# A change to a kernel

A Trainium2 kernel in Tile. Each change is traced through the code before it is run; then its result is given, and at the end why.

## The inputs

From the reference program:

~~~python
D_MODEL = 1024
BATCH = 1
SEQ = 2048
DEPTH = 1
D_MIX = D_MODEL
GLA_HEADS = 4
GLA_VW = D_MIX // 2
GLA_KW = GLA_VW // 2
GLA_DV = GLA_VW // GLA_HEADS
GLA_DK = GLA_KW // GLA_HEADS
GLA_GATE_RANK = 16
GLA_GATE_NORM = 16.0
GLA_CHUNK = 64
RWKV_VW = D_MIX - GLA_VW
RWKV_HEAD = 64
RWKV_HEADS = RWKV_VW // RWKV_HEAD
DECAY_LORA = 64
AAA_LORA = 64
GATE_LORA = 128
MV_LORA = 32
GN_EPS = 64e-5
D_FF = 128 * ((8 * D_MODEL // 3 + 127) // 128)
CONV_W = 3
NORM_EPS = 1e-6
N_MOD = 6
GLA_COLS = 2 * GLA_KW + 2 * GLA_VW + GLA_GATE_RANK
RWKV_COLS = 3 * RWKV_VW + DECAY_LORA + AAA_LORA + GATE_LORA
IN_COLS = GLA_COLS + RWKV_COLS
kernel_name = 'hybrid_gla_rwkv7_convffn_adaln'
_first_inputs = setup_inputs
_narrow_inputs = setup_inputs
~~~

The reference program's inputs, by name, type and shape:

~~~text
x: float32 [1, 2048, 1024]
c: float32 [1, 1024]
ada_w: float32 [1, 1024, 6144]
ada_b: float32 [1, 6144]
norm_mix_g: float32 [1, 1024]
w_in: float32 [1, 1024, 3344]
w_in_vres: float32 [0, 1024, 32]
gla_gk_up: float32 [1, 16, 256]
gla_gk_b: float32 [1, 256]
gla_norm_g: float32 [1, 128]
rwkv_mu: float32 [1, 1792]
rwkv_mu_vres: float32 [0, 32]
w_lora_up: float32 [1, 64, 512]
w0: float32 [1, 512]
a_lora_up: float32 [1, 64, 512]
a0: float32 [1, 512]
g_lora_up: float32 [1, 128, 512]
v_lora_up: float32 [0, 32, 512]
v0: float32 [0, 512]
k_k: float32 [1, 512]
k_a: float32 [1, 512]
r_k: float32 [1, 8, 64]
gn_g: float32 [1, 512]
gn_b: float32 [1, 512]
w_out: float32 [1, 1024, 1024]
norm_ffn_g: float32 [1, 1024]
ffn_up: float32 [1, 1024, 5632]
ffn_conv_w: float32 [1, 3, 5632]
ffn_conv_b: float32 [1, 5632]
ffn_down: float32 [1, 2816, 1024]
final_g: float32 [1024]
~~~

## The kernel

This version passes the check below. Parts that the changes do not touch are left out, as marked.

~~~python
from contextlib import ExitStack
import numpy as np
import concourse.bass as bass
import concourse.tile as tile
from concourse import mybir
from concourse._compat import with_exitstack
F32 = mybir.dt.float32
F32R = mybir.dt.float32r
BF16 = mybir.dt.bfloat16
U32 = mybir.dt.uint32
AF = mybir.ActivationFunctionType
ALU = mybir.AluOpType
P = 128
D = 1024
KT = 8
NB = 512
CQ = 128
NC_ = 2
NH = 22
DFF = 2816
EPS = 1e-6
GN_EPS = 64e-5
DECAY = float(np.exp(-0.5))
TQ, TK, TV, TG, TZ, TR, TRK, TRV, TWA, TPG = 0, 2, 4, 8, 12, 13, 17, 21, 25, 26
NPROJ = 27
_CL = {}
# ... lines 27 to 31 left out
NCST = _off
def constants():
    c = np.zeros((P, NCST), np.float32)
    def put(name, a):
        o, w = _CL[name]
        a = np.asarray(a, np.float32).reshape(a.shape[0], -1)
        assert a.shape[1] == w
        c[:a.shape[0], o:o + w] = a
    i = np.arange(P)
    j64 = np.arange(64)
    same = (i[:, None] // 64) == (i[None, :] // 64)
    put("ident", np.eye(P))
    put("m64", np.broadcast_to(np.arange(256) % 64 > 0, (P, 256)))
    put("bones", same)
    put("cen", np.eye(P) - same / 64.0)
    put("strict", (i[:, None] % 64) < j64[None, :])
    put("incl", (i[:, None] % 64) <= j64[None, :])
    put("half", np.stack([(i % 32) < 16, (i % 32) >= 16], 1))
    put("inv", ((i % 32) < 16)[:, None] & (np.arange(32)[None, :] >= 16))
    ind = np.zeros((P, 4, 8))
    for j in range(4):
        ind[:64, j, 2 * j] = 1
        ind[64:, j, 2 * j + 1] = 1
    put("ind", ind)
    jj = (i % 64)[:, None]
    ii = j64[None, :]
    ms = [((jj // (2 * s)) == (ii // (2 * s))) & (jj % (2 * s) < s) & (ii % (2 * s) >= s) for s in (32, 16, 8, 4, 2, 1)]
    ms.append(jj == ii)
    put("glam", np.stack(ms, 1))
    t = i[:, None]
    p = i[None, :]
    w = [t > p]
    for s in (64, 32, 16, 8, 4, 2, 1):
        ref = (p // (2 * s)) * 2 * s + s - 1
        left = p % (2 * s) < s
        w.append(np.where(left, (t > p) & (t <= ref), (t > ref) & (t <= p)))
    w.append(t <= p)
    put("wlev", np.stack(w, 1))
    return c
_VL = {}
_off = 0
for _n, _w in (("ada_b", 48), ("norm_mix_g", 8), ("norm_ffn_g", 8), ("gla_norm_g", 1), ("mu", 14),
               ("w0", 4), ("a0", 4), ("k_k", 4), ("k_a", 4), ("r_k", 4), ("gn_g", 4), ("gn_b", 4),
               ("conv_w", 132), ("conv_b", 44), ("final_g", 8), ("zone", 1)):
    _VL[_n] = (_off, _w)
    _off += _w
NVEC = _off
@with_exitstack
def hybrid_kernel(ctx, tc, x, cst, vec, c_row, ada_t, w_in, w_first, w_z, gk_up, wa_up, g_up,
                  w_out, ffn_up, ffn_down, out, T=2048):
    nc = tc.nc
    NBLK = T // NB
    V = nc.vector
    A = nc.scalar
    G = nc.gpsimd
    PE = nc.tensor
    const = ctx.enter_context(tc.tile_pool(name="const", bufs=1))
    dram = ctx.enter_context(tc.tile_pool(name="dram", bufs=1, space=bass.MemoryType.DRAM))
    ph1 = ExitStack()
    psum_s = ctx.enter_context(tc.tile_pool(name="psum_s", bufs=2, space=bass.MemoryType.PSUM))
    pools = {"psum": ph1.enter_context(tc.tile_pool(name="psum1", bufs=2, space=bass.MemoryType.PSUM)), "g": 2}
    def transpose(out, in_):
        PE.transpose(out=out, in_=in_, identity=ident)
    def gbank():
        return pools["psum"].tile([P, 512], F32, name="g_bank", tag="g", bufs=pools["g"])
    def bank(tag):
        own = tag in ("rs", "rj")
        return (psum_s if own else pools["psum"]).tile([P, 512], F32, name=tag + "_bank", tag=tag, bufs=1 if own else 2)
    vt = const.tile([P, NVEC], F32, name="vt")
    nc.sync.dma_start(out=vt, in_=vec)
    def vcol(name, k=0, n=1):
        o, w = _VL[name]
        return vt[:, o + k:o + k + n]
    c0 = _CL["wlev"][0]
    ct = const.tile([P, c0], F32, name="ct")
    def cc(name):
        o, w = _CL[name]
        return ct[:, o:o + w]
    ident = cc("ident")
    mhalf = const.tile([P, 8], F32, name="mhalf")
    V.memset(mhalf, -0.5)
    proj = [[None] * NPROJ for _ in range(NBLK)]
    groups = ((TQ, 2), (TK, 2), (TV, 4), (TG, 4), (TZ, 1), (TR, 4), (TRK, 4), (TRV, 4), (TWA, 1), (TPG, 1))
    pd = [{t0: dram.tile([P, n, NB], F32, name=f"proj_{b}_{t0}") for t0, n in groups} for b in range(NBLK)]
    mixd = [dram.tile([P, 8, NB], F32, name=f"mix_{b}") for b in range(NBLK)]
    x2d = [dram.tile([P, KT, NB], F32, name=f"x2_{b}") for b in range(NBLK)]
    mod = const.tile([P, 48], F32, name="mod")
    rn2 = const.tile([P, NBLK, 4], F32, name="rn2")
    ones1 = const.tile([P, 1], F32, name="ones1")
    V.memset(ones1, 1.0)
    cl = ph1.enter_context(tc.tile_pool(name="cl", bufs=1))
    pools["w"] = ph1.enter_context(tc.tile_pool(name="wp1", bufs=2))
    pools["np"], pools["nst"], pools["nhl"], pools["nev"] = 2, 5, 3, 2
    pools["h"] = ph1.enter_context(tc.tile_pool(name="hp1", bufs=1))
    pools["hb"] = 9
    split_n = [0]
    class Weights:
        def __init__(self, src, split=True, cols=1024):
            n = pools["np"]
            step = 1024 // n
            self.step = step
            self.st, self.hi, self.lo = [], [], []
            for i in range((cols + step - 1) // step):
                w = min(step, cols - i * step)
                t = pools["w"].tile([P, step], F32, name="w_st", tag="wst", bufs=pools["nst"])
                nc.sync.dma_start(out=t[:, 0:w], in_=src[:, i * step:i * step + w])
                self.st.append(t)
                if split:
                    hi = pools["w"].tile([P, step], F32R, name="w_hi", tag="whi", bufs=pools["nhl"])
                    lo = pools["w"].tile([P, step], F32R, name="w_lo", tag="wlo", bufs=pools["nhl"])
                    A.copy(out=hi[:, 0:w], in_=t[:, 0:w])
                    split_n[0] += 1
                    eng = G if split_n[0] % 3 == 0 else V
                    eng.tensor_tensor(out=lo[:, 0:w], in0=t[:, 0:w], in1=hi[:, 0:w].bitcast(F32), op=ALU.subtract)
                    self.hi.append(hi)
                    self.lo.append(lo)
        def cut(self, which, a, n):
            i = a // self.step
            return which[i][:, a - i * self.step:a - i * self.step + n]
        def pair(self, a, n):
            return self.cut(self.hi, a, n), self.cut(self.lo, a, n)
    QB, VB, ON_POOL = 1, 1, (6, 7)
    acc2 = const.tile([P, 96], F32, name="ada_acc")
    def ada_dot(ft):
        ws = Weights(ada_t[ft], split=False).st
        for i in range(2):
            V.scalar_tensor_tensor(out=ws[i], in0=ws[i], scalar=0.5, in1=scr[:, i * NB:(i + 1) * NB], op0=ALU.mult, op1=ALU.mult,
                                   accum_out=acc2[:, i * 48 + ft:i * 48 + ft + 1])
    def ada_rest():
        for ft in range(16, 48):
            ada_dot(ft)
            yield
        V.tensor_tensor(out=mod[:, 16:48], in0=acc2[:, 16:48], in1=acc2[:, 64:96], op=ALU.add)
        V.tensor_tensor(out=mod[:, 16:48], in0=mod[:, 16:48], in1=vcol("ada_b", 16, 32), op=ALU.add)
        V.scalar_tensor_tensor(out=mod[:, 32:40], in0=mod[:, 32:40], scalar=1.0, in1=vcol("norm_ffn_g", 0, 8), op0=ALU.add, op1=ALU.mult)
    def sum_tok(sums):
        ps = gbank()
        for t in range(4):
            PE.matmul(out=ps[:, t:t + 1], lhsT=sums[:, t * P:(t + 1) * P], rhs=ones1, start=True, stop=True)
        return ps
    def rstd_tok(r, ps):
        V.tensor_scalar(out=r, in0=ps[:, 0:4], scalar1=1.0 / D, scalar2=EPS, op0=ALU.mult, op1=ALU.add)
        G.tensor_tensor(out=r, in0=r, in1=mhalf[:, 0:4], op=ALU.pow)
    def spread(np_, r):
        ps = gbank()
        for t in range(4):
            PE.matmul(out=ps[:, t * P:(t + 1) * P], lhsT=r[:, t:t + 1].broadcast_to([P, P]), rhs=ident, start=True, stop=True)
        rb = np_.tile([P, NB], F32, name="rbc", tag="ns", bufs=1)
        A.copy(out=rb, in_=ps)
        return rb
    def add_square(np_, acc, src, first, eng):
        if first:
            A.activation(out=acc, in_=src, func=AF.Square)
        else:
            sq = np_.tile([P, NB], F32, name="x_sq", tag="sq", bufs=1)
            A.activation(out=sq, in_=src, func=AF.Square)
            eng.tensor_tensor(out=acc, in0=acc, in1=sq, op=ALU.add)
    def modulate(np_, src, rb, at, ks, h):
        for k in ks:
            hi, lo = hpair()
            h.append((hi, lo))
            xk = np_.tile([P, NB], F32, name="x_k", tag="xt", bufs=2)
            nc.sync.dma_start(out=xk, in_=src(k))
            V.scalar_tensor_tensor(out=xk, in0=xk, scalar=mod[:, at + 8 + k:at + 9 + k], in1=rb, op0=ALU.mult, op1=ALU.mult)
            A.activation(out=hi, in_=xk, func=AF.Identity, bias=mod[:, at + k:at + k + 1])
            V.scalar_tensor_tensor(out=lo, in0=xk, scalar=mod[:, at + k:at + k + 1], in1=hi.bitcast(F32), op0=ALU.add, op1=ALU.subtract)
    def gemm3(ps, w, h):
        for k in range(KT):
            wh, wl = w.pair(k * P, P)
            hi, lo = h[k]
            PE.matmul(out=ps, lhsT=wh, rhs=hi, start=k == 0, stop=False)
            PE.matmul(out=ps, lhsT=wh, rhs=lo, start=False, stop=False)
            PE.matmul(out=ps, lhsT=wl, rhs=hi, start=False, stop=k == KT - 1)
    ap = ph1.enter_context(tc.tile_pool(name="ap", bufs=2))
    carry = const.tile([P, 14], F32, name="carry")
    G.memset(carry, 0.0)
    omu = const.tile([P, 14], F32, name="omu")
    V.tensor_scalar(out=omu, in0=vcol("mu", 0, 14), scalar1=-1.0, scalar2=1.0, op0=ALU.mult, op1=ALU.add)
    def dst_of(b, t):
        for t0, n in groups:
            if t0 <= t < t0 + n:
                return pd[b][t0][:, t - t0, :]
    def hpair():
        hi = pools["h"].tile([P, NB], F32R, name="h_hi", tag="hhi", bufs=pools["hb"])
        lo = pools["h"].tile([P, NB], F32R, name="h_lo", tag="hlo", bufs=pools["hb"])
        return hi, lo
    ahead = {}
    EXTRA = pools["hb"] - KT
    def stats_a(b):
        src = lambda k: x[k, :, b * NB:(b + 1) * NB]
        acc = ap.tile([P, NB], F32, name="x_ss", tag="ns", bufs=1)
        for k in range(KT):
            xk = ap.tile([P, NB], F32, name="x_k", tag="xt", bufs=2)
            nc.sync.dma_start(out=xk, in_=src(k))
            add_square(ap, acc, xk, k == 0, G)
        r = const.tile([P, 4], F32, name=f"rn1_{b}")
        rstd_tok(r, sum_tok(acc))
        return r
    def stage_a(b, ks):
        src = lambda k: x[k, :, b * NB:(b + 1) * NB]
        if ks[0] == 0:
            ahead[b] = (spread(ap, ahead[b]), [])
        modulate(ap, src, ahead[b][0], 0, ks, ahead[b][1])
    def evacuate(b, t, ps):
        ev = ap.tile([P, NB], F32, name="ev", tag="ev", bufs=pools["nev"])
        if t < TZ:
            A.activation(out=ev, in_=ps, func=AF.Copy, scale=0.125 if t < TK else 1.0)
        else:
            m = t - TR
            A.activation(out=ev, in_=ps, func=AF.Copy, scale=omu[:, m:m + 1])
            V.scalar_tensor_tensor(out=ev[:, 1:NB], in0=ps[:, 0:NB - 1], scalar=vcol("mu", m), in1=ev[:, 1:NB], op0=ALU.mult, op1=ALU.add)
            G.tensor_tensor(out=ev[:, 0:1], in0=ev[:, 0:1], in1=carry[:, m:m + 1], op=ALU.add)
            A.activation(out=carry[:, m:m + 1], in_=ps[:, NB - 1:NB], func=AF.Copy, scale=vcol("mu", m))
        nc.sync.dma_start(out=dst_of(b, t), in_=ev)
    def stage_b(b):
        h = ahead.pop(b)[1]
        order = [TZ] + [t for t in range(8 if b == 0 else 0, TZ)] + [TWA, TPG] + [TR + i for i in range(12)]
        for i_, t in enumerate(order):
            if b + 1 < NBLK:
                if i_ == len(order) - 15:
                    ahead[b + 1] = stats_a(b + 1)
                if i_ == len(order) - 7:
                    stage_a(b + 1, range(0, EXTRA))
                if i_ == len(order) - 1:
                    stage_a(b + 1, range(EXTRA, KT))
            if t == TZ:
                ps = gbank()
                w = Weights(w_z, split=False, cols=KT * 32)
                for i in range(2):
                    for p_ in range(2):
                        for j in range(4):
                            k = 4 * i + j
                            PE.matmul(out=ps[32 * j:32 * j + 32], lhsT=w.cut(w.st, k * 32, 32), rhs=h[k][p_].bitcast(F32),
                                      start=i == 0 and p_ == 0, stop=i == 1 and p_ == 1)
                ev = ap.tile([P, NB], F32, name="ev", tag="ev", bufs=pools["nev"])
                A.activation(out=ev, in_=ps, func=AF.Identity, bias=vcol("zone"))
                nc.sync.dma_start(out=pd[b][TZ][:, 0, :], in_=ev)
                yield
                continue
            ps = gbank()
            gemm3(ps, Weights(w_in[t if t < TZ else t - 1]), h)
            evacuate(b, t, ps)
            yield
    filler, lag = [None], [500]
    def fill(n=1):
        at = tc.cur_priority
        tc.cur_priority = at + lag[0]
        for _ in range(n):
            if filler[0] is not None and next(filler[0], "end") == "end":
                filler[0] = None
        tc.cur_priority = at
    def stage_d(b):
        h = []
        for k in range(KT):
            hi, lo = hpair()
            h.append((hi, lo))
            m = ap.tile([P, NB], F32, name="mx", tag="ev", bufs=pools["nev"])
            nc.sync.dma_start(out=m, in_=mixd[b][:, k, :])
            A.copy(out=hi, in_=m)
            V.tensor_tensor(out=lo, in0=m, in1=hi.bitcast(F32), op=ALU.subtract)
        acc = ap.tile([P, NB], F32, name="x_ss", tag="ns", bufs=1)
        for ft in range(KT):
            ps = gbank()
            gemm3(ps, Weights(w_out[ft]), h)
            xr = ap.tile([P, NB], F32, name="xr", tag="xt", bufs=2)
            nc.sync.dma_start(out=xr, in_=x[ft, :, b * NB:(b + 1) * NB])
            V.scalar_tensor_tensor(out=xr, in0=ps, scalar=mod[:, 16 + ft:17 + ft], in1=xr, op0=ALU.mult, op1=ALU.add)
            add_square(ap, acc, xr, ft == 0, G)
            nc.sync.dma_start(out=x2d[b][:, ft, :], in_=xr)
            yield
        rstd_tok(rn2[:, b], sum_tok(acc))
    cp = ph1.enter_context(tc.tile_pool(name="cp", bufs=1))
    cg = ph1.enter_context(tc.tile_pool(name="cg", bufs=1))
    late = ("rw_sv", "rw_uv", "rw_yq", "s_tmp", "hn_rkrj", "yf0", "yf1", "p1s", "g_up_sb", "rw_v", "rw_pg", "rw_bv", "rw_ec",
            "rw_rbk", "rw_t", "rw_bkt", "rw_mab", "rw_y16", "rw_x32", "rw_z32")
    def ctile(shape, dt, name, tag=None, bufs=1):
        tag = tag or name
        early = tag.startswith("gl_") or tag in ("wlev", "gk_up_sb", "qz", "atf", "atd0", "atd1", "sc_row")
        return (cl if tag in late else cg if early else cp).tile(shape, dt, name=name, tag=tag, bufs=bufs)
    def cst1(shape, name, src=None, dt=F32):
        t = ctile(shape, dt, name)
        if src is not None:
            nc.sync.dma_start(out=t, in_=src)
        return t
    slots = (("rw_bk", 1), ("rw_rbk", 2), ("rw_rbk", 2), ("gl_vg", VB))
    scr = ctile([P, D], F32, name="sc_row")
    nc.sync.dma_start(out=scr, in_=c_row.broadcast_to([P, D]))
    x0 = []
    for i in range(4):
        t_ = ctile([P, 2, NB], F32, name="x0", tag=slots[i][0], bufs=slots[i][1])
        nc.sync.dma_start(out=t_, in_=x[2 * i:2 * i + 2, :, 0:NB].rearrange("k p t -> p k t"))
        x0.append(t_)
    nc.sync.dma_start(out=ct, in_=cst[:, 0:c0])
    th = ctile([P, D], F32, name="sc_th", tag="gl_d", bufs=2)
    A.activation(out=th, in_=scr, func=AF.Tanh, scale=0.5)
    V.scalar_tensor_tensor(out=scr, in0=th, scalar=1.0, in1=scr, op0=ALU.add, op1=ALU.mult)
    ss = ap.tile([P, NB], F32, name="x_ss", tag="ns", bufs=1)
    for i in range(4):
        sq = ctile([P, 2, NB], F32, name="x0_sq", tag="rw_t", bufs=2)
        A.activation(out=sq, in_=x0[i], func=AF.Square)
        if i == 0:
            V.tensor_tensor(out=ss, in0=sq[:, 0], in1=sq[:, 1], op=ALU.add)
        else:
            for j in range(2):
                V.tensor_tensor(out=ss, in0=ss, in1=sq[:, j], op=ALU.add)
    r0 = const.tile([P, 4], F32, name="rn1_0")
    rstd_tok(r0, sum_tok(ss))
    rb = spread(ap, r0)
    b1 = const.tile([P, 8], F32, name="ada_b1")
    V.tensor_scalar(out=b1, in0=vcol("ada_b", 8, 8), scalar1=1.0, scalar2=None, op0=ALU.add)
    banks = [gbank(), gbank()] + [bank(t_) for t_ in ("gl", "gl", "rp", "rp", "rs", "rj")]
    h0 = []
    for k in range(KT):
        for ft in (8 + k, k):
            w = ctile([P, D], F32, name="ada_st", tag=("gl_d", "rw_t")[k % 2], bufs=2)
            nc.sync.dma_start(out=w, in_=ada_t[ft])
            V.scalar_tensor_tensor(out=w, in0=w, scalar=0.5, in1=scr, op0=ALU.mult, op1=ALU.mult, accum_out=acc2[:, ft:ft + 1])
        V.tensor_scalar(out=mod[:, 8 + k:9 + k], in0=acc2[:, 8 + k:9 + k], scalar1=b1[:, k:k + 1], scalar2=vcol("norm_mix_g", k), op0=ALU.add, op1=ALU.mult)
        V.tensor_tensor(out=mod[:, k:k + 1], in0=acc2[:, k:k + 1], in1=vcol("ada_b", k), op=ALU.add)
        xk = x0[k // 2][:, k % 2]
        G.tensor_tensor(out=xk, in0=xk, in1=rb, op=ALU.mult)
        hi, lo = hpair()
        A.activation(out=hi, in_=xk, func=AF.Identity, scale=mod[:, 8 + k:9 + k], bias=mod[:, k:k + 1])
        A.activation(out=xk, in_=xk, func=AF.Identity, scale=mod[:, 8 + k:9 + k], bias=mod[:, k:k + 1])
        V.tensor_tensor(out=lo, in0=xk, in1=hi.bitcast(F32), op=ALU.subtract)
        h0.append((hi, lo))
        w = Weights(w_first[k])
        for j in range(8):
            wh, wl = w.pair(j * P, P)
            PE.matmul(out=banks[j], lhsT=wh, rhs=hi, start=k == 0, stop=False)
            PE.matmul(out=banks[j], lhsT=wh, rhs=lo, start=False, stop=False)
            PE.matmul(out=banks[j], lhsT=wl, rhs=hi, start=False, stop=k == KT - 1)
    for i, t in enumerate((TQ, TK, TV, TV + 2)):
        t_ = ctile([P, 2, NB], F32, name="p0", tag=slots[i][0], bufs=slots[i][1])
        for j in range(2):
            A.activation(out=t_[:, j], in_=banks[2 * i + j], func=AF.Copy, scale=0.125 if t == TQ else 1.0)
        dst = pd[0][min(t, TV)]
        nc.sync.dma_start(out=dst[:, t - min(t, TV):t - min(t, TV) + 2], in_=t_)
    ahead[0] = (rb, h0)
    wa_up = cst1([P, 512], "wa_up", wa_up)
    g_up_sb = cst1([P, 512], "g_up_sb", g_up)
    gk_up_sb = cst1([P, 256], "gk_up_sb", gk_up)
    wlev = cst1([P, 1152], "wlev", dt=F32R)
    for i_ in range(3):
        wtmp = ap.tile([P, 384], F32, name="wtmp", tag="ev", bufs=pools["nev"])
        nc.sync.dma_start(out=wtmp, in_=cst[:, c0 + i_ * 384:c0 + (i_ + 1) * 384])
        A.copy(out=wlev[:, i_ * 384:(i_ + 1) * 384], in_=wtmp)
    w0h = cst1([P, 4], "w0h")
    V.tensor_scalar(out=w0h, in0=vcol("w0", 0, 4), scalar1=0.5, scalar2=None, op0=ALU.mult)
    a0h = cst1([P, 4], "a0h")
    V.tensor_scalar(out=a0h, in0=vcol("a0", 0, 4), scalar1=0.5, scalar2=None, op0=ALU.mult)
    kah = cst1([P, 8], "kah")
    V.tensor_scalar(out=kah[:, 0:4], in0=vcol("k_a", 0, 4), scalar1=0.5, scalar2=None, op0=ALU.mult)
    V.tensor_scalar(out=kah[:, 4:8], in0=vcol("k_a", 0, 4), scalar1=-0.5, scalar2=1.0, op0=ALU.mult, op1=ALU.add)
    gng_h = cst1([P, 1], "gng_h")
    V.tensor_scalar(out=gng_h, in0=vcol("gla_norm_g"), scalar1=0.5, scalar2=None, op0=ALU.mult)
    yfs = [cst1([P, NC_, 4, 64], f"yf{i}") for i in range(2)]
    p1s = cst1([P, 2, 4, 64], "p1s")
# ... lines 390 to 401 left out
    def gla(b, ch):
# ... lines 403 to 411 left out
        ps = bank("gl")
        PE.matmul(out=ps[:, 0:256], lhsT=z, rhs=gk_up_sb, start=True, stop=True)
        ga = ctile([P, 256], F32, name="gl_ga", tag="gl_ga")
        A.activation(out=ga, in_=ps[:, 0:256], func=AF.Abs)
        A.activation(out=ga, in_=ga, func=AF.Exp, scale=-1.0)
        A.activation(out=ga, in_=ga, func=AF.Ln, bias=1.0)
        V.scalar_tensor_tensor(out=ga, in0=ps[:, 0:256], scalar=0.0, in1=ga, op0=ALU.min, op1=ALU.subtract)
        gh = ctile([P, 2, 256], F32R, name="gl_gh", tag="gl_gh")
        A.copy(out=gh[:, 0], in_=ga)
        V.tensor_tensor(out=gh[:, 1], in0=ga, in1=gh[:, 0].bitcast(F32), op=ALU.subtract)
# ... lines 422 to 426 left out
        A.copy(out=vtk, in_=vps.rearrange("p (h d) -> p h d", h=4))
# ... lines 428 to 500 left out
        G.tensor_scalar(out=rn, in0=rn, scalar1=1.0 / 128.0, scalar2=EPS, op0=ALU.mult, op1=ALU.add)
        G.tensor_tensor(out=rn, in0=rn, in1=mhalf[:, 0:4], op=ALU.pow)
        V.tensor_tensor(out=osb, in0=opv, in1=rn.unsqueeze(2).broadcast_to([P, 4, P]), op=ALU.mult)
# ... lines 504 to 507 left out
        A.activation(out=osq, in_=vg[:, 1], func=AF.Tanh, scale=0.5)
        V.scalar_tensor_tensor(out=osq, in0=osq, scalar=1.0, in1=vg[:, 1], op0=ALU.add, op1=ALU.mult)
        V.scalar_tensor_tensor(out=osq, in0=xpv, scalar=gng_h[:, 0:1], in1=osq, op0=ALU.mult, op1=ALU.mult)
        nc.sync.dma_start(out=mixd[b][:, 0:4, cs], in_=osq)
    def qp(name, tag=None):
        return ctile([P, 4, CQ], F32, name=name, tag=tag or name, bufs=1)
    def head_norm(sq, tag, pre):
        ps = bank(tag)
# ... lines 516 to 519 left out
        G.tensor_tensor(out=rk, in0=rk, in1=mhalf, op=ALU.pow)
        rx = ctile([P, 8, 64], F32, name="hn_rx", tag="rw_e" if tag == "rp" else "s_tmp", bufs=1)
        A.copy(out=rx, in_=rk.unsqueeze(2).broadcast_to([P, 8, 64]))
# ... lines 523 to 528 left out
    def rwkv_p(b, q, n):
        cs = slice(q * CQ, (q + 1) * CQ)
        K, R = qp("rw_k"), qp("rw_r")
        VV = ctile([P, 4, CQ], F32, name="rw_v", tag="rw_v", bufs=2)
# ... lines 533 to 540 left out
        A.activation(out=wa[0:64], in_=wa[0:64], func=AF.Tanh)
# ... lines 542 to 549 left out
        G.tensor_scalar(out=lw, in0=lw, scalar1=-0.5 * DECAY, scalar2=-0.5 * DECAY, op0=ALU.mult, op1=ALU.add)
# ... lines 551 to 553 left out
        G.tensor_scalar(out=an, in0=an, scalar1=-0.5, scalar2=-0.5, op0=ALU.mult, op1=ALU.add)
# ... lines 555 to 567 left out
        A.activation(out=e65[:, :, :, 1:65], in_=lw.rearrange("p j (c t) -> p j c t", t=64), func=AF.Exp)
        A.activation(out=lw, in_=lw, func=AF.Exp, scale=-1.0)
        eiv = lw.rearrange("p j (c t) -> p j c t", t=64)
        V.tensor_copy(out=ec, in_=e65[:, :, :, 64])
        V.tensor_tensor(out=kp_, in0=kp_, in1=K, op=ALU.mult)
        G.tensor_tensor(out=an, in0=an, in1=kk, op=ALU.mult)
# ... lines 574 to 577 left out
        T_ = ctile([P, NC_, 4, 3, 64], F32, name="rw_t", tag="rw_t", bufs=2)
# ... lines 579 to 581 left out
        V.tensor_tensor(out=tv[:, 2], in0=rc, in1=e65[:, :, :, 1:65], op=ALU.mult)
# ... lines 583 to 604 left out
        md = dram.tile([2, 8, 4 * 1040], F32, name="inv_a", tag="inv_a", bufs=2)
# ... lines 606 to 616 left out
        ps = bank("rp")
# ... lines 618 to 620 left out
        V.tensor_tensor(out=bv, in0=pv, in1=VV, op=ALU.mult)
# ... lines 622 to 631 left out
    def rwkv_i(p):
# ... lines 633 to 640 left out
        yld = dram.tile([2, 8, 4, 16, 16], F32, name="inv_y", tag="inv_y", bufs=2)
# ... lines 642 to 653 left out
        V.transpose(out=flat(x32), in_=flat(z32))
        ps = bank("rj")
        pv = ps.rearrange("p (a t) -> p a t", t=32)
        for a_ in range(8):
# ... lines 658 to 661 left out
        A.copy(out=qm, in_=pv[:, 0:8])
        ps = bank("rj")
        pv = ps.rearrange("p (a t) -> p a t", t=32)
        for a_ in range(8):
# ... lines 666 to 668 left out
        V.copy_predicated(out=z32, mask=inv_m, data=pv[:, 0:8])
        V.transpose(out=flat(x32), in_=flat(z32))
# ... lines 671 to 676 left out
        ps = bank("rj")
        pv = ps.rearrange("p (a t) -> p a t", t=32)
        for a_ in range(8):
# ... lines 680 to 686 left out
        ps = bank("rj")
        pv = ps.rearrange("p (a t) -> p a t", t=32)
        for a_ in range(8):
# ... lines 690 to 696 left out
    def values(n, c):
        VV = parts[n]["VV"]
        if "sv" not in state:
            state["sv"] = ctile([P, 2, 4, 64], F32, name="rw_sv", tag="rw_sv", bufs=2)
            G.memset(state["sv"][0:64, 0], 0.0)
            G.memset(state["sv"][64:128, 1], 0.0)
        sv = state["sv"]
        uv = ctile([P, 2, 4, 64], F32, name="rw_uv", tag="rw_uv", bufs=2)
        ps = bank("rj")
        pv = ps.rearrange("p (h d) -> p h d", h=8)
        for h in range(4):
# ... lines 708 to 710 left out
        for t_ in (sv, uv):
            A.copy(out=t_[64:128, 0], in_=pv[64:128, 0:4])
            A.copy(out=t_[0:64, 1], in_=pv[0:64, 0:4])
        state["uv"] = uv
    def rwkv_s(n):
# ... lines 716 to 721 left out
        for c in range(NC_):
            sv, uv = state["sv"], state["uv"]
            ps = bank("rs")
            pv = ps.rearrange("p (h d) -> p h d", h=8)
            for h in range(4):
                for par in range(2):
                    PE.matmul(out=pv[par * 64:par * 64 + 64, h, :], lhsT=T_[:, c, h, par, :], rhs=sv[:, par, h, :], start=True, stop=True)
            for par in range(2):
                r = slice(par * 64, par * 64 + 64)
                A.copy(out=p1s[r, par], in_=pv[r, 0:4])
            ps = bank("rs")
            pv = ps.rearrange("p (h d) -> p h d", h=8)
            for h in range(4):
                for par in range(2):
                    PE.matmul(out=pv[par * 64:par * 64 + 64, h, :], lhsT=yf[:, c, h, :], rhs=p1s[:, par, h, :], start=True, stop=True)
            for par in range(2):
                r = slice(par * 64, par * 64 + 64)
                A.copy(out=uv[r, par], in_=pv[r, 0:4])
            fill()
            ps = bank("rs")
            pv = ps.rearrange("p (h d) -> p h d", h=8)
            for h in range(4):
# ... lines 744 to 750 left out
            state["sv"] = svn
            nn, nc_ = (n, 1) if c == 0 else (n + 1, 0)
            if nn < len(units):
                values(nn, nc_)
            ps = bank("rs")
            pv = ps.rearrange("p (h d) -> p h d", h=8)
            for h in range(4):
                for par in range(2):
                    r = slice(par * 64, par * 64 + 64)
                    PE.matmul(out=pv[r, h, :], lhsT=sv[r, par, h, :], rhs=T_[r, c, h, 2, :], start=h == 0, stop=False)
            for h in range(4):
                for par in range(2):
                    r = slice(par * 64, par * 64 + 64)
                    PE.matmul(out=pv[r, h, :], lhsT=uv[:, par, h, :], rhs=rbk[:, c, par, h, :], start=False, stop=h == 3)
            A.copy(out=yq[:, :, c * 64:(c + 1) * 64], in_=pv[:, 0:4])
        if n % 4 != 3:
            rwkv_j(parts[n + 1], n + 1)
        ysq = ctile([P, 4, CQ], F32, name="rw_ysq", tag="s_tmp", bufs=1)
        A.activation(out=ysq, in_=yq, func=AF.Square)
        nx = head_norm(ysq, "rj", lambda o, i: V.tensor_scalar(out=o, in0=i, scalar1=1.0 / 64.0, scalar2=GN_EPS, op0=ALU.mult, op1=ALU.add))
        for j in range(4):
            V.scalar_tensor_tensor(out=yq[:, j], in0=yq[:, j], scalar=vcol("gn_g", j), in1=nx[:, j], op0=ALU.mult, op1=ALU.mult)
            V.scalar_tensor_tensor(out=yq[:, j], in0=yq[:, j], scalar=vcol("gn_b", j), in1=bv[:, j], op0=ALU.add, op1=ALU.add)
        A.activation(out=pg, in_=pg, func=AF.Tanh, scale=0.5)
        G.tensor_scalar(out=pg, in0=pg, scalar1=0.5, scalar2=0.5, op0=ALU.mult, op1=ALU.add)
        ps = bank("rj")
        pv = ps.rearrange("p (j t) -> p j t", j=4)
        for j in range(4):
            PE.matmul(out=pv[:, j, :], lhsT=g_up_sb[:, j * P:(j + 1) * P], rhs=pg, start=True, stop=True)
        V.tensor_tensor(out=yq, in0=pv, in1=yq, op=ALU.mult)
        nc.sync.dma_start(out=mixd[b][:, 4:8, cs], in_=yq)
        if n % 4 == 3 and n + 1 < len(units):
            rwkv_j(parts[n + 1], n + 1)
    filler[0] = stage_b(0)
    fill(100)
    rest = ada_rest()
    units = [(b, q) for b in range(NBLK) for q in range(4)]
    nu = len(units)
    parts = {}
    def spare():
        for b in range(NBLK - 1):
            yield from stage_d(b)
    def boundary(n):
        if n % 4 == 0:
            if n > 0:
                fill(100)
            nb = n // 4 + 1
            if nb == NBLK:
                lag[0] = 2000
            filler[0] = stage_b(nb) if nb < NBLK else spare()
    def prepare(n):
        parts[n] = rwkv_p(*units[n], n)
        rwkv_i(parts[n])
        for _ in range(ADA_N):
            next(rest, None)
    ADA_N = 3
    boundary(0)
    prepare(0)
    rwkv_j(parts[0], 0)
    prepare(1)
    gla(*units[0])
    gla(*units[1])
    for n in range(nu):
        if n + 2 < nu:
            boundary(n + 2)
        rwkv_s(n)
        parts.pop(n)
        if n + 2 < nu:
            prepare(n + 2)
# ... lines 820 to 823 left out
    HB = 2
    pools["psum"] = ctx.enter_context(tc.tile_pool(name="psum2", bufs=6, space=bass.MemoryType.PSUM, reuse_waits="tile"))
    pools["g"] = 6
    lp = ctx.enter_context(tc.tile_pool(name="lp", bufs=1, reuse_waits="tile"))
    ep = ctx.enter_context(tc.tile_pool(name="ep", bufs=2, reuse_waits="tile"))
    pools["w"] = ctx.enter_context(tc.tile_pool(name="wp2", bufs=2, reuse_waits="tile"))
    pools["np"], pools["nst"], pools["nhl"], pools["nev"] = 1, 2, 3, 2
    hps = [ctx.enter_context(tc.tile_pool(name=f"hp2{i}", bufs=8, reuse_waits="tile")) for i in range(2)]
    pools["hb"] = 8
    ap = ctx.enter_context(tc.tile_pool(name="np2", bufs=2, reuse_waits="tile"))
    ccar = lp.tile([P, 2 * NH, 2], F32, name="ccar", bufs=1)
    G.memset(ccar, 0.0)
    o_cw, _ = _VL["conv_w"]
    def conv_tile(t, hs):
        w = Weights(ffn_up[t])
        cvs = []
        for h in hs:
            ps = gbank()
            gemm3(ps, w, h)
            ub = ep.tile([P, NB + 2], F32, name="ub", tag="ub")
            G.tensor_copy(out=ub[:, 0:2], in_=ccar[:, t])
            A.copy(out=ub[:, 2:NB + 2], in_=ps)
            cv = ep.tile([P, NB], F32, name="cv", tag="cv", bufs=4)
            A.activation(out=cv, in_=ps, func=AF.Identity, scale=vt[:, o_cw + 88 + t:o_cw + 89 + t], bias=vcol("conv_b", t))
            V.scalar_tensor_tensor(out=cv, in0=ub[:, 1:NB + 1], scalar=vt[:, o_cw + 44 + t:o_cw + 45 + t], in1=cv, op0=ALU.mult, op1=ALU.add)
            V.scalar_tensor_tensor(out=cv, in0=ub[:, 0:NB], scalar=vt[:, o_cw + t:o_cw + t + 1], in1=cv, op0=ALU.mult, op1=ALU.add)
            G.tensor_copy(out=ccar[:, t], in_=ub[:, NB:NB + 2])
            cvs.append(cv)
        return cvs
    def stage_h(b):
        h = []
        pools["h"] = hps[1 - b % 2]
        modulate(ap, lambda k: x2d[b][:, k, :], spread(ap, rn2[:, b]), 24, range(KT), h)
        return h
    kgroups = ((0, 5), (5, 10), (10, 14), (14, 18), (18, 22))
    def stage_e(e, hs):
        bs_ = range(e * HB, (e + 1) * HB)
        acc = [[lp.tile([P, NB], F32, name="acc", tag="acc", bufs=8 * HB) for _ in range(KT)] for _ in bs_]
        sums = [lp.tile([P, NB], F32, name="x_ss", tag="fs", bufs=HB) for _ in bs_]
        nxt = []
        for k0, k1 in kgroups:
            hid = []
            for j in range(k0, k1):
                cgs = conv_tile(j, hs)
                cvs = conv_tile(NH + j, hs)
                hid.append([])
                for cg, cv in zip(cgs, cvs):
                    th = ep.tile([P, NB], F32, name="th", tag="th")
                    A.activation(out=th, in_=cg, func=AF.Tanh, scale=0.5)
                    V.scalar_tensor_tensor(out=th, in0=th, scalar=1.0, in1=cg, op0=ALU.add, op1=ALU.mult)
                    V.scalar_tensor_tensor(out=th, in0=th, scalar=0.5, in1=cv, op0=ALU.mult, op1=ALU.mult)
                    pl, sfx, nb_ = (ep, "a", 3 * HB) if j - k0 < 3 else (lp, "b", 2 * HB)
                    hh = pl.tile([P, NB], F32R, name="hh", tag="hh" + sfx, bufs=nb_)
                    hl = pl.tile([P, NB], F32R, name="hl", tag="hl" + sfx, bufs=nb_)
                    A.copy(out=hh, in_=th)
                    V.tensor_tensor(out=hl, in0=th, in1=hh.bitcast(F32), op=ALU.subtract)
                    hid[-1].append((hh, hl))
            n = k1 - k0
            last = k1 == NH
            if last and (e + 1) * HB < NBLK:
                pools["h"] = hps[0]
                for _ in stage_d(NBLK - 1):
                    pass
                nxt = [stage_h(b) for b in range((e + 1) * HB, (e + 2) * HB)]
            for ft in range(KT):
                w = Weights(ffn_down[ft][:, k0 * P:k1 * P], cols=n * P)
                for i, b in enumerate(bs_):
                    ps = gbank()
                    for j in range(n):
                        wh, wl = w.pair(j * P, P)
                        hh, hl = hid[j][i]
                        PE.matmul(out=ps, lhsT=wh, rhs=hh, start=j == 0, stop=False)
                        PE.matmul(out=ps, lhsT=wh, rhs=hl, start=False, stop=False)
                        PE.matmul(out=ps, lhsT=wl, rhs=hh, start=False, stop=j == n - 1)
                    a_ = acc[i][ft]
                    if k0 == 0:
                        nc.sync.dma_start(out=a_, in_=x2d[b][:, ft, :])
                    V.scalar_tensor_tensor(out=a_, in0=ps, scalar=mod[:, 40 + ft:41 + ft], in1=a_, op0=ALU.mult, op1=ALU.add)
                    if last:
                        add_square(ap, sums[i], a_, ft == 0, V)
        for i, b in enumerate(bs_):
            r = ep.tile([P, 4], F32, name="rn3", tag="rn3", bufs=2)
            rstd_tok(r, sum_tok(sums[i]))
            rb = spread(ap, r)
            for ft in range(KT):
                a_ = acc[i][ft]
                V.scalar_tensor_tensor(out=a_, in0=a_, scalar=vcol("final_g", ft), in1=rb, op0=ALU.mult, op1=ALU.mult)
                nc.sync.dma_start(out=out[ft, :, b * NB:(b + 1) * NB], in_=a_)
        return nxt
    hs = [stage_h(b) for b in range(HB)]
    for e in range(NBLK // HB):
        hs = stage_e(e, hs)
def layout(inputs):
    f = lambda n: np.asarray(inputs[n])
    ca = np.ascontiguousarray
    def fm(v):
        return np.asarray(v).reshape(-1, P).T
    def col_tiles(w):
        k, n = w.shape
        return ca(w.reshape(k // P, P, n // P, P).transpose(2, 1, 0, 3).reshape(n // P, P, k))
    ada_w, ada_b = f("ada_w")[0], f("ada_b")[0]
    w_in = f("w_in")[0]
    cw = f("ffn_conv_w")[0]
    mu = f("rwkv_mu")[0]
    vec = np.zeros((P, NVEC), np.float32)
    def put(n, a):
        o, w = _VL[n]
        assert a.shape == (P, w), (n, a.shape)
        vec[:, o:o + w] = a
    put("ada_b", fm(ada_b))
    put("norm_mix_g", fm(f("norm_mix_g")[0]))
    put("norm_ffn_g", fm(f("norm_ffn_g")[0]))
    put("gla_norm_g", fm(f("gla_norm_g")[0]))
    put("mu", fm(mu))
    for n in ("w0", "a0", "k_k", "k_a", "gn_g", "gn_b"):
        put(n, fm(f(n)[0]))
    put("r_k", fm(f("r_k")[0].reshape(-1)))
    put("conv_w", np.concatenate([fm(cw[j]) for j in range(3)], 1))
    put("conv_b", fm(f("ffn_conv_b")[0]))
    put("final_g", fm(f("final_g")))
    put("zone", (np.arange(P) == 16)[:, None])
    wz = np.zeros((KT, P, 32), np.float32)
    wz[:, :, 0:16] = w_in[:, 1536:1552].reshape(KT, P, 16)
    gk = np.zeros((4, 32, 256), np.float32)
    gk[:, 0:16] = f("gla_gk_up")[0]
    gk[0, 16] = f("gla_gk_b")[0]
    return {
        "x": ca(f("x")[0].T.reshape(KT, P, -1)),
        "cst": constants(),
        "vec": vec,
        "c_row": ca(f("c")[0:1]),
        "ada_t": ca(ada_w.T.reshape(48, P, D)),
        "w_in": col_tiles(np.concatenate([w_in[:, 0:1536], w_in[:, 1552:]], 1)),
        "w_first": ca(w_in[:, 0:D].reshape(KT, P, D)),
        "w_z": ca(wz.transpose(1, 0, 2).reshape(P, KT * 32)),
        "gk_up": gk.reshape(P, 256),
        "wa_up": np.concatenate([f("w_lora_up")[0], f("a_lora_up")[0]], 0),
        "g_up": ca(f("g_lora_up")[0]),
        "w_out": col_tiles(f("w_out")[0]),
        "ffn_up": col_tiles(f("ffn_up")[0]),
        "ffn_down": col_tiles(f("ffn_down")[0]),
    }
def kernel(**inputs):
    import concourse.bacc as bacc
    from concourse.bass_utils import run_bass_kernel_spmd
    nc = bacc.Bacc("TRN2", target_bir_lowering=False, num_devices=1)
    arrays = layout(inputs)
    args = {n: nc.dram_tensor("in_" + n, a.shape, mybir.dt.from_np(a.dtype), kind="ExternalInput").ap() for n, a in arrays.items()}
    out = nc.dram_tensor("out_0", (KT, P, 2048), F32, kind="ExternalOutput").ap()
    with tile.TileContext(nc, schedule_with_timeline_sim=True) as tc:
        hybrid_kernel(tc, out=out, **args)
    r = run_bass_kernel_spmd(nc, [{"in_" + n: a for n, a in arrays.items()}], core_ids=[0])
    return np.ascontiguousarray(r.results[0]["out_0"].reshape(D, 2048).T).reshape(1, 2048, D)
~~~

## The check

Each version is built for the chip and then run in the instruction-level simulator with its race detector on. The run must end, and the outputs must be finite and agree with the reference within bounds. A version can fail by a data race, a semaphore race, a deadlock, NaN or inf, wrong values, a read of memory that it has not written, or a refusal by the build. The simulator fills memory that was never written with NaN and refuses most reads of bytes that still belong to an earlier tile. Tile gives a tile its slot at its first write; tiles of one tag take their slots in the order in which the code first writes them, while other ready work may be reordered; a deadlock over slots is found when the kernel is built. The race detector takes semaphore waits and drains, with what follows from them, as order. Queue order serves between TensorE's matmuls and transposes, except in the row-tile case below; on another engine it does not order a compute instruction's write after an earlier compute instruction's read, whatever the distance. It also counts as data races, when nothing orders them, two engines on one PSUM bank and 32-partition quadrant, reads included; two matmuls from different row tiles of one tiling mode into one bank and quadrant; and two Pool instructions in which different Q7 cores both read or both write the same 16 partitions, the cores being counted from each operand's start partition. A wait on an engine's compute instruction covers its earlier compute instructions. Most reads of SBUF or PSUM bytes last written under another tensor's name are refused, padding included.

## Change 1, to the kernel above

~~~diff
--- before.py
+++ after.py
@@ -94,6 +94,7 @@
         PE.transpose(out=out, in_=in_, identity=ident)
     def gbank():
         return pools["psum"].tile([P, 512], F32, name="g_bank", tag="g", bufs=pools["g"])
+    pools["norm"] = gbank
     def bank(tag):
         own = tag in ("rs", "rj")
         return (psum_s if own else pools["psum"]).tile([P, 512], F32, name=tag + "_bank", tag=tag, bufs=1 if own else 2)
@@ -165,7 +166,7 @@
         V.tensor_tensor(out=mod[:, 16:48], in0=mod[:, 16:48], in1=vcol("ada_b", 16, 32), op=ALU.add)
         V.scalar_tensor_tensor(out=mod[:, 32:40], in0=mod[:, 32:40], scalar=1.0, in1=vcol("norm_ffn_g", 0, 8), op0=ALU.add, op1=ALU.mult)
     def sum_tok(sums):
-        ps = gbank()
+        ps = pools["norm"]()
         for t in range(4):
             PE.matmul(out=ps[:, t:t + 1], lhsT=sums[:, t * P:(t + 1) * P], rhs=ones1, start=True, stop=True)
         return ps
@@ -173,7 +174,7 @@
         V.tensor_scalar(out=r, in0=ps[:, 0:4], scalar1=1.0 / D, scalar2=EPS, op0=ALU.mult, op1=ALU.add)
         G.tensor_tensor(out=r, in0=r, in1=mhalf[:, 0:4], op=ALU.pow)
     def spread(np_, r):
-        ps = gbank()
+        ps = pools["norm"]()
         for t in range(4):
             PE.matmul(out=ps[:, t * P:(t + 1) * P], lhsT=r[:, t:t + 1].broadcast_to([P, P]), rhs=ident, start=True, stop=True)
         rb = np_.tile([P, NB], F32, name="rbc", tag="ns", bufs=1)
@@ -272,7 +273,7 @@
             gemm3(ps, Weights(w_in[t if t < TZ else t - 1]), h)
             evacuate(b, t, ps)
             yield
-    filler, lag = [None], [500]
+    filler, lag = [None], [1000]
     def fill(n=1):
         at = tc.cur_priority
         tc.cur_priority = at + lag[0]
@@ -796,7 +797,7 @@
                 fill(100)
             nb = n // 4 + 1
             if nb == NBLK:
-                lag[0] = 2000
+                lag[0] = 1000
             filler[0] = stage_b(nb) if nb < NBLK else spare()
     def prepare(n):
         parts[n] = rwkv_p(*units[n], n)
@@ -856,61 +857,95 @@
         modulate(ap, lambda k: x2d[b][:, k, :], spread(ap, rn2[:, b]), 24, range(KT), h)
         return h
     kgroups = ((0, 5), (5, 10), (10, 14), (14, 18), (18, 22))
+    def hidden(j, hs, idx):
+        cgs = conv_tile(j, hs)
+        cvs = conv_tile(NH + j, hs)
+        out_ = []
+        for cg, cv in zip(cgs, cvs):
+            th = ep.tile([P, NB], F32, name="th", tag="th")
+            A.activation(out=th, in_=cg, func=AF.Tanh, scale=0.5)
+            V.scalar_tensor_tensor(out=th, in0=th, scalar=1.0, in1=cg, op0=ALU.add, op1=ALU.mult)
+            V.scalar_tensor_tensor(out=th, in0=th, scalar=0.5, in1=cv, op0=ALU.mult, op1=ALU.mult)
+            pl, sfx, nb_ = (ep, "a", 3 * HB) if idx < 3 else (lp, "b", 2 * HB)
+            hh = pl.tile([P, NB], F32R, name="hh", tag="hh" + sfx, bufs=nb_)
+            hl = pl.tile([P, NB], F32R, name="hl", tag="hl" + sfx, bufs=nb_)
+            A.copy(out=hh, in_=th)
+            V.tensor_tensor(out=hl, in0=th, in1=hh.bitcast(F32), op=ALU.subtract)
+            out_.append((hh, hl))
+        return out_
+    def down(ft, w, n, hid, i, a_, first, b):
+        ps = gbank()
+        for j in range(n):
+            wh, wl = w.pair(j * P, P)
+            hh, hl = hid[j][i]
+            PE.matmul(out=ps, lhsT=wh, rhs=hh, start=j == 0, stop=False)
+            PE.matmul(out=ps, lhsT=wh, rhs=hl, start=False, stop=False)
+            PE.matmul(out=ps, lhsT=wl, rhs=hh, start=False, stop=j == n - 1)
+        if first:
+            nc.sync.dma_start(out=a_, in_=x2d[b][:, ft, :])
+        V.scalar_tensor_tensor(out=a_, in0=ps, scalar=mod[:, 40 + ft:41 + ft], in1=a_, op0=ALU.mult, op1=ALU.add)
+    def finish(b, acc, sums):
+        r = lp.tile([P, 4], F32, name="rn3", tag="rn3", bufs=2)
+        rstd_tok(r, sum_tok(sums))
+        rb = spread(ap, r)
+        for ft in range(KT):
+            a_ = acc[ft]
+            if ft % 3 == 2:
+                G.tensor_tensor(out=a_, in0=a_, in1=rb, op=ALU.mult)
+                A.activation(out=a_, in_=a_, func=AF.Copy, scale=vcol("final_g", ft))
+            else:
+                V.scalar_tensor_tensor(out=a_, in0=a_, scalar=vcol("final_g", ft), in1=rb, op0=ALU.mult, op1=ALU.mult)
+            nc.sync.dma_start(out=out[ft, :, b * NB:(b + 1) * NB], in_=a_)
+    kgroups = ((0, 5), (5, 10), (10, 14), (14, 18), (18, 22))
+    pending = []
     def stage_e(e, hs):
         bs_ = range(e * HB, (e + 1) * HB)
-        acc = [[lp.tile([P, NB], F32, name="acc", tag="acc", bufs=8 * HB) for _ in range(KT)] for _ in bs_]
-        sums = [lp.tile([P, NB], F32, name="x_ss", tag="fs", bufs=HB) for _ in bs_]
+        acc = sums = None
         nxt = []
         for k0, k1 in kgroups:
             hid = []
             for j in range(k0, k1):
-                cgs = conv_tile(j, hs)
-                cvs = conv_tile(NH + j, hs)
-                hid.append([])
-                for cg, cv in zip(cgs, cvs):
-                    th = ep.tile([P, NB], F32, name="th", tag="th")
-                    A.activation(out=th, in_=cg, func=AF.Tanh, scale=0.5)
-                    V.scalar_tensor_tensor(out=th, in0=th, scalar=1.0, in1=cg, op0=ALU.add, op1=ALU.mult)
-                    V.scalar_tensor_tensor(out=th, in0=th, scalar=0.5, in1=cv, op0=ALU.mult, op1=ALU.mult)
-                    pl, sfx, nb_ = (ep, "a", 3 * HB) if j - k0 < 3 else (lp, "b", 2 * HB)
-                    hh = pl.tile([P, NB], F32R, name="hh", tag="hh" + sfx, bufs=nb_)
-                    hl = pl.tile([P, NB], F32R, name="hl", tag="hl" + sfx, bufs=nb_)
-                    A.copy(out=hh, in_=th)
-                    V.tensor_tensor(out=hl, in0=th, in1=hh.bitcast(F32), op=ALU.subtract)
-                    hid[-1].append((hh, hl))
+                hid.append(hidden(j, hs, j - k0))
+                while pending:
+                    finish(*pending.pop(0))
+            if acc is None:
+                acc = [[lp.tile([P, NB], F32, name="acc", tag="acc", bufs=8 * HB) for _ in range(KT)] for _ in bs_]
+                sums = [lp.tile([P, NB], F32, name="x_ss", tag="fs", bufs=HB) for _ in bs_]
             n = k1 - k0
             last = k1 == NH
-            if last and (e + 1) * HB < NBLK:
+            more = last and (e + 1) * HB < NBLK
+            if more:
                 pools["h"] = hps[0]
-                for _ in stage_d(NBLK - 1):
-                    pass
-                nxt = [stage_h(b) for b in range((e + 1) * HB, (e + 2) * HB)]
+                d3 = stage_d(NBLK - 1)
+                for _ in range(KT):
+                    next(d3)
+                h2 = stage_h((e + 1) * HB)
+            def weights(ft):
+                return Weights(ffn_down[ft][:, k0 * P:k1 * P], cols=n * P)
+            def one(ft, w, i):
+                down(ft, w, n, hid, i, acc[i][ft], k0 == 0, bs_[i])
+                if last:
+                    add_square(ap, sums[i], acc[i][ft], ft == 0, V)
+            if last and not more:
+                for i in range(HB):
+                    for ft in range(KT):
+                        one(ft, weights(ft), i)
+                    finish(bs_[i], acc[i], sums[i])
+                continue
             for ft in range(KT):
-                w = Weights(ffn_down[ft][:, k0 * P:k1 * P], cols=n * P)
-                for i, b in enumerate(bs_):
-                    ps = gbank()
-                    for j in range(n):
-                        wh, wl = w.pair(j * P, P)
-                        hh, hl = hid[j][i]
-                        PE.matmul(out=ps, lhsT=wh, rhs=hh, start=j == 0, stop=False)
-                        PE.matmul(out=ps, lhsT=wh, rhs=hl, start=False, stop=False)
-                        PE.matmul(out=ps, lhsT=wl, rhs=hh, start=False, stop=j == n - 1)
-                    a_ = acc[i][ft]
-                    if k0 == 0:
-                        nc.sync.dma_start(out=a_, in_=x2d[b][:, ft, :])
-                    V.scalar_tensor_tensor(out=a_, in0=ps, scalar=mod[:, 40 + ft:41 + ft], in1=a_, op0=ALU.mult, op1=ALU.add)
-                    if last:
-                        add_square(ap, sums[i], a_, ft == 0, V)
-        for i, b in enumerate(bs_):
-            r = ep.tile([P, 4], F32, name="rn3", tag="rn3", bufs=2)
-            rstd_tok(r, sum_tok(sums[i]))
-            rb = spread(ap, r)
-            for ft in range(KT):
-                a_ = acc[i][ft]
-                V.scalar_tensor_tensor(out=a_, in0=a_, scalar=vcol("final_g", ft), in1=rb, op0=ALU.mult, op1=ALU.mult)
-                nc.sync.dma_start(out=out[ft, :, b * NB:(b + 1) * NB], in_=a_)
+                w = weights(ft)
+                for i in range(HB):
+                    one(ft, w, i)
+                if more and ft == 1:
+                    for _ in d3:
+                        pass
+                if more and ft == 2:
+                    nxt = [h2, stage_h((e + 1) * HB + 1)]
+        if more:
+            pending.extend((b, acc[i], sums[i]) for i, b in enumerate(bs_))
         return nxt
     hs = [stage_h(b) for b in range(HB)]
+    pools["norm"] = lambda: bank("rj")
     for e in range(NBLK // HB):
         hs = stage_e(e, hs)
 def layout(inputs):
~~~

### Trace

1. The hunks, in the diff's order:
 - `pools["norm"] = gbank`: a new indirection to the bank used by the norm helpers. No buffer changes yet.
 - `sum_tok` and `spread`: their PSUM tile now comes from `pools["norm"]()`.
 - `lag` goes from 500 to 1000, and `lag[0] = 2000` becomes 1000. These are priorities only.
 - `hidden`, `down`: the old bodies moved into functions. Tags th, hha/hhb, hla/hlb, g and the acc tiles are unchanged.
 - `finish`: the final norm. `rn3` moves from `ep` to `lp` with bufs=2, and every third tile uses G then A.
 - `stage_e`: acc and sums are created after the first hidden group. `finish` of the previous pair is deferred through `pending`. `stage_d(NBLK - 1)` is advanced by KT steps, then `stage_h(2)` is traced, the rest of `stage_d` comes at ft == 1, and `stage_h(3)` at ft == 2.
 - `pools["norm"] = lambda: bank("rj")` is set after the first two `stage_h` calls. Tag rj lives in `psum_s` with bufs=1.

2. Priorities. `fill` adds `lag[0]` to `tc.cur_priority` and restores it. Trace order is unchanged, so first-write order per tag is unchanged. Dependencies are still derived by Tile. This closes.

3. Norm bank in phase 1. Before the last hunk `pools["norm"]` is `gbank`. It reads `pools["psum"]` at call time, so phase 1 uses psum1 and the first `stage_h` calls use psum2, as before. `psum_s` is entered on `ctx`, not `ph1`, so bank rj still exists in phase 2. PSUM then holds psum2's 6 banks plus rs and rj, 8 in all. This closes.

4. `hidden`. `idx = j - k0` runs 0..4. The first three take (ep, "a", 6) and the others (lp, "b", 4). With HB = 2 one group needs 6 a-pairs and at most 4 b-pairs, the same count as the old code. `hid[j][i]` keeps the order j then i. Closed.

5. Could acc of e = 1 starve on slots? Tag acc has 16 slots, all held by e = 0 until `finish`. At e = 1, j = 0, `while pending: finish(*pending.pop(0))` reads and stores all 16. The new acc tiles are first written in `down` with `first`, after that. `sums` has 2 slots, released by `sum_tok` in `finish`, and the e = 1 ones are first written in the last group. No cycle there.

6. Legality in `finish`. `G.tensor_tensor(out=a_, in0=a_, in1=rb)` has a_ in `lp` and rb in `ap`, both SBUF, so Pool touches no PSUM. `A.activation(... AF.Copy, scale=vcol(...))` takes a [P,1] scale as `evacuate` does, and G to A on a_ is a tracked dependency. `rn3` is [P,4] in lp with 2 slots, and the second `finish` of a pair takes the second slot. Values are (a*rb)*g against (a*g)*rb, equal to rounding.

7. The split of `stage_d`, with e = 0, k0 = 18, k1 = 22, `more` true. `d3 = stage_d(3)`. The generator yields once per ft:
`add_square(ap, acc, xr, ft == 0, G)` ... `yield`.
The first `next` runs to the yield at ft = 0, and the eighth to the yield at ft = 7. The line after the loop, `rstd_tok(rn2[:, b], sum_tok(acc))`, has not been traced. So after eight steps acc of `stage_d` is written and still has a reader to come.

8. Which h pool does it use? `pools["h"] = hps[0]` precedes, so its 8 pairs replace block 1's h (`hps[1 - 1 % 2]` = hps[0]), whose last conv use has been traced. `stage_h(2)` takes hps[1], which block 0 held, also finished. `stage_h(3)` takes hps[0] after all eight gemm3 calls. The h pools close.

9. Is `rn2[:, 3]` written before `stage_h(3)` reads it? `for _ in d3` comes at ft == 1 and `stage_h` at ft == 2. `rn2[:, 2]` comes from `spare()`, whose loop covers b = 0..2; its draining call may be among lines left out (820 to 823), but the old code read it too. This value question closes.

10. What of the single-slot tag ns? `stage_d`: `acc = ap.tile([P, NB], F32, name="x_ss", tag="ns", bufs=1)`. `spread`: `rb = np_.tile([P, NB], F32, name="rbc", tag="ns", bufs=1)`. `ap` is now the np2 pool; both the `stage_d` closure and `stage_h` use this same variable, so both tiles share one slot. First writes on ns: acc by the ft = 0 Square, then rb by `A.copy(out=rb, in_=ps)` in `h2 = stage_h(2)`. That rb cannot get the slot until acc is released, after the matmuls `lhsT=sums[...]` of `sum_tok(acc)`, traced at ft == 1.

11. By itself a later-traced reader might still be scheduled earlier, as other ready work may be reordered. Can these matmuls be? `sum_tok(acc)` writes a tile from `pools["norm"]()`, that is `bank("rj")` with `bufs=1 if own`: one slot. First writes on tag rj near here:
 - rj tile S: `spread` inside `stage_h(2)`, written by its four matmuls from `rn2[:, 2]`;
 - rj tile M: `sum_tok(acc)` at ft == 1.
S is first written before M in the code, so S takes the slot first. S is released only when its reader `A.copy(out=rb, in_=ps)` has run.

12. The chain closes on itself:
 - A.copy to rb needs the ns slot, held by `stage_d`'s acc;
 - acc's release needs `sum_tok(acc)`'s matmuls;
 - those need the rj slot, held by S;
 - S's release needs that same A.copy to rb.
No instruction outside breaks it: `down` at ft 0 and 1 uses tag g, and `add_square` there uses sq and fs. The cycle does not depend on priorities or timing. The old code drained `stage_d` with `for _ in stage_d(NBLK - 1): pass` before any `stage_h`, so acc's last reader preceded rb.

13. Remaining places. In the e = 1 last group `last and not more` holds, so each block runs 8 ft and then `finish`; there `sum_tok` precedes `spread`, so rj and ns pass on in order. Weights tags wst/whi/wlo are written and consumed in order. The left-out parts (constants, gla, head_norm, rwkv_*, values) do not bear on the cycle.

14. Weighing. Operands are legal, h pools and acc slots close, and values look right. Step 12 is a slot cycle over ns and rj, certain on every schedule, with NBLK = 4 reaching it once at e = 0. Slot deadlocks are found when the kernel is built, before any simulated race or value could appear. The forecast is a deadlock.

Verdict before the run: it deadlocks (chance of passing: 4 in 100).

### Result

The version deadlocked.

~~~text
DeadlockException: Deadlock detected!
Tile acc_24093 (needed by I-24133, InstDMACopy from kernel.py::885) is waiting for a slot of tag 'acc' (without tag= or offset=, a tile's tag is its name) of pool 'lp' (bufs=16); all of that tag's slots are held by acc_18489, acc_18490, acc_18491, acc_18492, acc_18493, acc_18494, acc_18495, acc_18496, acc_18497, acc_18498, acc_18499, acc_18500, acc_18501, acc_18502, acc_18503, acc_18504.
Tile rbc_22783 (needed by I-22784, InstTensorCopy from kernel.py::181) is waiting for a slot of tag 'ns' of pool 'np2' (bufs=1); all of that tag's slots are held by x_ss_22475.
Tile x_k_22801 (needed by I-22802, InstDMACopy from kernel.py::195) is waiting for a slot of tag 'xt' of pool 'np2' (bufs=2); all of that tag's slots are held by x_k_22787, x_k_22794.
Tile rj_bank_22917 (needed by I-22918, InstMatmult from kernel.py::171) is waiting for a slot of tag 'rj' of pool 'psum_s' (bufs=1); all of that tag's slots are held by rj_bank_22778.
Tile w_hi_23527 (needed by I-23529, InstTensorCopy from kernel.py::143) is waiting for a slot of tag 'whi' of pool 'wp2' (bufs=3); all of that tag's slots are held by w_hi_23229, w_hi_23301, w_hi_23455.
Tile w_st_23685 (needed by I-23686, InstDMACopy from kernel.py::138) is waiting for a slot of tag 'wst' of pool 'wp2' (bufs=2); all of that tag's slots are held by w_st_23525, w_st_23613.
If the tiles on a line above must be live at the same time, raise bufs= for their tag or give some of them another tag.
  line 1008, in kernel: with tile.TileContext(nc, schedule_with_timeline_sim=True) as tc:
~~~

## Trying a fix

Steps 10 to 12 found it. `rbc_22783` waits for `ns` of `np2`, held by `x_ss_22475`; `rj_bank_22917`, whose matmuls would release that, waits for `rj`, held by `rj_bank_22778`. `stage_h(2)` must be traced after the drain of `d3`; moving it keeps the drain deferred and takes no further slot.

~~~diff
--- before.py
+++ after.py
@@ -920,5 +920,4 @@
                 for _ in range(KT):
                     next(d3)
-                h2 = stage_h((e + 1) * HB)
             def weights(ft):
                 return Weights(ffn_down[ft][:, k0 * P:k1 * P], cols=n * P)
@@ -940,4 +939,5 @@
                     for _ in d3:
                         pass
+                    h2 = stage_h((e + 1) * HB)
                 if more and ft == 2:
                     nxt = [h2, stage_h((e + 1) * HB + 1)]
~~~

Now `sum_tok(acc)` takes rj first, its reader frees it, and acc leaves ns before `rb` is written; `stage_h(3)` follows on both tags. The other waiting lines of the message should be downstream. No tile is added, so space is unchanged, and h2 still exists before `nxt` is built at ft == 2. The remaining risk is a second fault in the deferred `finish`, whose rj and ns uses appear to pass on in order. Chance of passing: 88 in 100.

The patched version passed the check.

The run confirms that the new trace order ends the wait over `ns` and `rj`, and that the deferred `finish` passes with it; the patched version was not run on a chip. The patch cures the fault. It gives up tracing `stage_h(2)` ahead of the drain. "must be traced after the drain" is too strong: a separate slot for the sum, if it fits, would also break the cycle.

## Why change 1 failed

The check states the rule: Tile gives a tile its slot at its first write, and tiles of one tag are first written in code order. A tag with one slot is safe only while the last reader of each tile can run without waiting for the next tile of that tag. The original kernel kept to this: it drained `stage_d(NBLK - 1)` before the `stage_h` calls of the next pair, and both norm helpers took their bank from `gbank()`, a tag with 6 slots in phase 2.

On a chip. The build stops while the instructions are being ordered, so no program exists and nothing reaches a chip.

The trace in hindsight. The forecast was right, by the true cause. Steps 7, 10, 11 and 12 decided it, and the message bears them out. Step 9 noted left-out lines for the drain of `spare()`, but the deadlock did not rest on them. The patched version, which moves one call and changes nothing else, also shows that the deferred `finish`, the `rj` norm bank and `pending` pass this check together; none of them was tested alone.

To carry over. When a change traces the first write of a new tile ahead of a reader of the tile whose slot it must take, check whether that reader waits, through a slot or a result, for work that itself needs the new tile. Here the reader needed the `rj` slot that the `spread` inside `stage_h(2)` held.
